# A change to a kernel

A Trainium2 kernel in raw Bass. Each change is traced through the code before it is run; then its result is given, and at the end why.

## The inputs

From the reference program:

~~~python
D_MODEL = 2048
BATCH = 1
SEQ = 256
DEPTH = 1
DEC_BATCH = 8
DEC_SEQ = 1
PAST_LEN = 2048
PAGE_SIZE = 128
N_HEADS = 8
HEAD_DIM = 64
V_DIM = 2 * HEAD_DIM
ATTN_QK_WIDTH = N_HEADS * 2 * HEAD_DIM
ATTN_V_WIDTH = N_HEADS * V_DIM
SSM_WIDTH = D_MODEL // 2
SSM_GROUP = 16
N_GROUPS = SSM_WIDTH // SSM_GROUP
STATE_DIM = 64
D_FF = 5504
CONV_W = 3
NUM_BUCKETS = 32
MAX_EXACT = NUM_BUCKETS // 2
MAX_DISTANCE = 128
Q_BLOCK = 128
LN_EPS = 1e-5
NEG_INF = -1e30
Q_END = ATTN_QK_WIDTH
K_END = 2 * ATTN_QK_WIDTH
V_END = K_END + ATTN_V_WIDTH
U_END = V_END + SSM_WIDTH
GA_END = U_END + D_MODEL
IN_WIDTH = GA_END + D_MODEL
kernel_name = 'diffattn_s5_gated_convffn_deepnorm_step'
~~~

The reference program's inputs, by name, type and shape:

~~~text
x_prompt: float32 [1, 256, 2048]
x_sample: float32 [8, 1, 2048]
cache_k: float32 [1, 160, 128, 8, 2, 64]
cache_v: float32 [1, 160, 128, 8, 128]
state_ssm_re: float32 [1, 8, 64, 64]
state_ssm_im: float32 [1, 8, 64, 64]
state_conv: float32 [1, 8, 2, 11008]
page_table: int32 [8, 16]
rel_bias: float32 [32, 8]
w_in: float32 [1, 2048, 8192]
lambda_q1: float32 [1, 64]
lambda_k1: float32 [1, 64]
lambda_q2: float32 [1, 64]
lambda_k2: float32 [1, 64]
subln_g: float32 [1, 128]
ssm_a_re: float32 [1, 64, 64]
ssm_a_im: float32 [1, 64, 64]
ssm_log_dt: float32 [1, 64]
ssm_b_re: float32 [1, 64, 64, 16]
ssm_b_im: float32 [1, 64, 64, 16]
ssm_c_re: float32 [1, 64, 16, 64]
ssm_c_im: float32 [1, 64, 16, 64]
ssm_d: float32 [1, 1024]
w_glu: float32 [1, 1024, 1024]
w_proj_attn: float32 [1, 1024, 2048]
w_proj_ssm: float32 [1, 1024, 2048]
w_out: float32 [1, 2048, 2048]
ln1_g: float32 [1, 2048]
ln1_b: float32 [1, 2048]
w_up: float32 [1, 2048, 11008]
conv_w: float32 [1, 3, 11008]
conv_b: float32 [1, 11008]
w_down: float32 [1, 5504, 2048]
ln2_g: float32 [1, 2048]
ln2_b: float32 [1, 2048]
~~~

## The kernel

This version passes the check below. Parts that the changes do not touch are left out, as marked.

~~~python
from contextlib import ExitStack
import numpy as np
import concourse.bass as bass
from concourse import mybir
ALU = mybir.AluOpType
ACT = mybir.ActivationFunctionType
AX = mybir.AxisListType
F32 = mybir.dt.float32
I32 = mybir.dt.int32
P = 128
D = 2048
T = 256
B = 8
N = T + B
H = 8
HD = 64
PAGES = 16
POOL_PAGES = 160
KW = H * 2 * HD
SW = 1024
G = 64
S = 64
C = 16
PAIRS = G // 2
FF = 5504
FT = FF // P
KT = D // P
HT = SW // P
NB = 32
SLOTS = 4
DOWN_A = 22
DOWN_B = FT - DOWN_A
ALPHA = 2.0 ** 0.25
EPS = 1e-5
LAM_INIT = 0.2
MASK = -1e30
PI = float(np.pi)
TWO_PI_DOWN = 6.2831845
MEAN_SHIFT = 1.0 / D
TOEP = 383
OH_TOEP, OH_PAGE, OH_NEW = 0, 384, 384 + PAGES * P
OH_COLS = OH_NEW + B * P
# ... lines 43 to 60 left out
def wait(eng, sem, value):
    if isinstance(value, int) and value <= 0:
        return
    eng.wait_ge(sem, value)
class Chain:
    def __init__(self, eng, sem):
        self.eng, self.sem, self.base, self.n = eng, sem, 0, 0
    def did(self, ins):
        ins.then_inc(self.sem, 1)
        self.n += 1
        return self.n
    def wait(self, n=None):
        wait(self.eng, self.sem, self.base + (self.n if n is None else n))
    def enter(self, i, first, per):
        self.outer, self.per = self.base + self.n, per
        self.base, self.n = self.outer + (i - first) * per, 0
    def leave(self, turns):
        assert self.n == self.per, (self.n, self.per)
        self.base, self.n = self.outer + turns * self.per, 0
def build(nc, a, out, scratch):
    with ExitStack() as ctx:
        def sb(name, cols, dt=F32, rows=P):
            return ctx.enter_context(nc.sbuf_tensor(name, [rows, cols], dt))
        def sem(name):
            return ctx.enter_context(nc.semaphore(name))
        w_in, w_glu, w_pa, w_ps, w_out, w_up, w_down = (
            a[name][0] for name in ("w_in", "w_glu", "w_proj_attn", "w_proj_ssm", "w_out", "w_up", "w_down"))
        ring = sb("weight_ring", SLOTS * KT * P)
        xt = sb("x_t", KT * N)
        big = sb("big", FT * N)
        gd = sb("gates_or_down", SLOTS * DOWN_A * P)
        mm = sb("matrices_or_merged", KT * N)
        att = sb("att", H * N)
        yg = sb("ssm_y", HT * N)
        c_rows = sb("c_rows", 2 * HT * P)
        conv_state = sb("conv_state_t", 2 * FT * 2 * B)
        conv_par = sb("conv_par", 4 * 2 * FT)
        par_rows = sb("parameter_rows", 4 * P)
        ln_par = sb("ln_par", 4 * KT)
        kv_new = sb("kv_new", 2 * KW)
        q_s = sb("q_sample", H * B)
        x0_rows = sb("x0_rows", 4 * P)
        x0 = sb("x0", 4 * P)
        xf = sb("x_final", 2 * 9 * PAIRS)
        ln_rows = xf[:, 0:4 * P]
        ident = sb("ident", P)
        ones = sb("ones", P)
        mean_w = sb("mean_w", P)
        v_mean_w = sb("v_mean_w", P)
        small = sb("small", 592)
        bias_pg = sb("bias_pages", PAGES * H)
        bias_nw = sb("bias_new", B * H)
        scan_par = sb("scan_par", 7 * PAIRS)
        score, prob = mm[:, KW:KW + 272], mm[:, KW + 272:KW + 544]
        page_no = sb("page_numbers", B * PAGES, I32, rows=1)
        multiples_i = q_s[:, 0:32].bitcast(I32)
        bank = [ctx.enter_context(nc.psum_tensor(f"bank{i}", [P, 512], F32)) for i in range(8)]
        def slot(j, kt):
            return ring[:, (j * KT + kt) * P:(j * KT + kt + 1) * P]
        def slot3(j, k0, k1):
            return ring[:, (j * KT + k0) * P:(j * KT + k1) * P].rearrange("p (k m) -> p k m", m=P)
        def down_slot(j, kt):
            return gd[:, (j * DOWN_A + kt) * P:(j * DOWN_A + kt + 1) * P]
        def xtile(k):
            return xt[:, k * N:(k + 1) * N]
        x3 = xt[:, :].rearrange("p (k n) -> p k n", n=N)
# ... lines 127 to 130 left out
        q_all = big[:, 10 * KW:11 * KW]
        st_rows = gd[0:2 * B, 0:2 * FF]
        k_new, v_new = kv_new[:, 0:KW], kv_new[:, KW:2 * KW]
        gate = gd[:, 0:2 * KT * N]
        merged = mm
        diag_q = mm[:, 0:KW]
        o_rows = c_rows[0:16, 0:KW]
        hid = big
        def cutter(tensor, start, end):
            at = [start]
            def cut(cols):
                at[0] += cols
                assert at[0] <= end
                return tensor[:, at[0] - cols:at[0]]
            return cut
        gcut = cutter(gd, 0, SLOTS * DOWN_A * P)
        bias = gcut(H * 384)
        u_all = gcut(HT * N)
        q_t, k_t, v_t, u_t = gcut(N), gcut(N), gcut(N), gcut(N)
# ... lines 150 to 159 left out
        mst = bcut(512)
        ang = bcut(2048)
        MT = mm[:, 0:HT * 512].rearrange("p (t c) -> p t c", t=HT)
        fcut = cutter(att, 0, H * N)
        acc = [fcut(N) for _ in range(4)]
        th = [fcut(N) for _ in range(2)]
        up10 = fcut(40)
        up_rows = yg[0:10, 0:512]
        cent_sq = c_rows[:, 0:4 * N]
        std_sb = yg[:, 512:512 + N]
        def sems(*names):
            return [sem(n) for n in names]
        ring_in = sems(*(f"weights_in{j}" for j in range(SLOTS)))
        down_in = sems(*(f"down_in{j}" for j in range(4)))
        k_in = sems(*(f"k_in{j}" for j in range(4)))
        v_in = sems(*(f"v_in{j}" for j in range(4)))
        xs_in, tab_in, par_in, st_in = sems("x_in", "table_in", "params_in", "state_in")
        rows_in, b_in, c_in, x0_in, page_in = sems("scan_rows_in", "b_in", "c_in", "x0_in", "pages_in")
        toep_out, toep_in = sems("toeplitz_out", "toeplitz_in")
        kv_stored, out_stored, upr_stored, y_stored = sems("kv_stored", "out_stored", "up_rows_stored", "y_stored")
# ... lines 180 to 185 left out
        slot_done, z_read, zv_read = sems("m_tiles_done", "m_tiles_read_by_act", "m_tiles_read_by_dve")
# ... lines 187 to 201 left out
        sq_ready, ms_done, root_ready, att_ready, glu_t, ssm_ready, merged_ready, r_ready = sems(
            "squares_ready", "mean_squares", "roots_ready", "att_ready", "glu_tanh", "ssm_ready", "merged_ready",
            "residual_ready")
        mean_done, cent_ready, csq_ready, var_done, std_ready, norm_ready, h_ready = sems(
            "mean_done", "centred", "centred_squares", "var_done", "std_ready", "normalised", "h_ready")
        tap0, tap_done, th_ready, th_used, hid_ready = sems("tap0", "taps_done", "tanh_ready", "tanh_used", "hidden_ready")
        upt_done, upt_read, down_used, yt_done, yt_read = sems(
            "up_rows_transposed", "up_rows_copied", "down_slots_used", "y_transposed", "y_copied")
        block = ctx.enter_context(nc.Block())
        L1, L2 = 4 * H, 8 * H
        GLU, PROJ, OUT = L2 + HT, L2 + HT + KT, L2 + HT + 2 * KT
        UP = OUT + 2 * FT
        @block.sync
        def _(sp):
            def load_slot(n, j, *parts):
                wait(sp, slot_done, n - SLOTS + 1)
                k0 = 0
                for w, rows, col in parts:
                    src = w[0:rows, bass.ds(col, P)].rearrange("(k p) m -> p k m", p=P)
                    sp.dma_start(slot3(j, k0, k0 + rows // P), src).then_inc(ring_in[j], 16)
                    k0 += rows // P
# ... lines 223 to 319 left out
            with sp.Fori(0, HT // 4) as i:
                for j in range(4):
                    load_slot(L2 + 4 * i + j, j, (w_glu, SW, i * 4 * P + j * P))
            with sp.Fori(0, KT // 4) as i:
                for j in range(4):
                    load_slot(GLU + 4 * i + j, j, (w_pa, SW, i * 4 * P + j * P), (w_ps, SW, i * 4 * P + j * P))
            with sp.Fori(0, KT // 4) as i:
                for j in range(4):
                    load_slot(PROJ + 4 * i + j, j, (w_out, D, i * 4 * P + j * P))
            def load_up(n, pairs):
                for q in range(pairs):
                    load_slot(OUT + 4 * n + 2 * q, 2 * q, (w_up, D, n * 2 * P + q * P))
                    load_slot(OUT + 4 * n + 2 * q + 1, 2 * q + 1, (w_up, D, FF + n * 2 * P + q * P))
            def store_up(n, pairs):
                sp.wait_ge(upt_read, n + 1)
                for v in range(2):
                    rows = up_rows.rearrange("r (q v m) -> r v q m", q=2, v=2)[:, v, 0:pairs, :]
                    cols = bass.ds(v * FF + n * 2 * P, pairs * P)
                    sp.dma_start(out["conv_prompt"][:, cols].rearrange("r (q m) -> r q m", m=P),
                                 rows[0:2]).then_inc(upr_stored, 16)
                    sp.dma_start(out["conv_sample"][0, :, 1, cols].rearrange("r (q m) -> r q m", m=P),
                                 rows[2:10]).then_inc(upr_stored, 16)
            load_up(0, 2)
            with sp.Fori(1, FT // 2) as n:
                load_up(n, 2)
                store_up(n - 1, 2)
            load_up(FT // 2, 1)
            store_up(FT // 2 - 1, 2)
            def load_down(n):
                for m in range(2):
                    for h, (k0, k1) in enumerate(((0, DOWN_A), (DOWN_A, FT))):
                        j = 2 * m + h
                        wait(sp, down_used, 4 * n + j - 3)
                        dst = gd[:, j * DOWN_A * P:(j * DOWN_A + k1 - k0) * P].rearrange("p (k m) -> p k m", m=P)
                        src = w_down[k0 * P:k1 * P, bass.ds(n * 2 * P + m * P, P)].rearrange("(k p) m -> p k m", p=P)
                        sp.dma_start(dst, src).then_inc(down_in[j], 16)
            load_down(0)
            store_up(FT // 2, 1)
            with sp.Fori(1, KT // 2) as n:
                load_down(n)
            for c in range(3):
                sp.wait_ge(yt_read, 4 * c + 4)
                rows = big[:, c * D:(c + 1) * D]
                if c < 2:
# ... lines 364 to 435 left out
                                          bass.bass_isa.ReduceOp.max).then_inc(gmax_ready, 1)
            for b in range(B):
                score_products(b)
        @block.tensor
        def _(pe):
            def transpose(dst, src):
                k = src.shape[0]
                return pe.transpose(dst, src, ident[0:k, 0:k])
# ... lines 444 to 507 left out
            def m_tile(j, dst, arrived, rhs):
                pe.wait_ge(ring_in[j], arrived)
                k_tiles = len(rhs)
                for k in range(k_tiles):
                    last = pe.matmul(dst[:, 0:N], slot(j, k), rhs[k], start=(k == 0), stop=(k == k_tiles - 1))
                last.then_inc(slot_done, 1)
# ... lines 514 to 670 left out
                for j in range(4):
                    pe.wait_ge(z_read, L2 + 4 * i + j - 1)
                    m_tile(j, bank[j % 2], 16 * (2 * H + i + 1), y_tiles)
            branch_tiles = ([att[:, k * N:(k + 1) * N] for k in range(HT)], [big[:, k * N:(k + 1) * N] for k in range(HT)])
            pe.wait_ge(z_read, GLU)
            pe.wait_ge(att_ready, 1)
            pe.wait_ge(ssm_ready, HT)
            def proj(i):
                for j in range(4):
                    wait(pe, zv_read, 4 * i + j - 1)
                    pe.wait_ge(ring_in[j], 16 * (2 * H + 2) + 32 * (i + 1))
                    for s in range(2):
                        for k in range(HT):
                            last = pe.matmul(bank[2 * s + j % 2][:, 0:N], slot(j, s * HT + k), branch_tiles[s][k],
                                             start=(k == 0), stop=(k == HT - 1))
                    last.then_inc(slot_done, 1)
            proj(0)
            with pe.Fori(1, 4) as i:
                proj(i)
            def mean_tile(n):
                return pe.matmul(bank[6][:, 0:N], mean_w[:, :], xtile(n), start=(n == 0), stop=(n == KT - 1))
            out_base = 16 * (2 * H + 2) + 32 * 4
            for n in range(KT):
                j = n % 4
                pe.wait_ge(zv_read, KT + n - 1)
                pe.wait_ge(ring_in[j], out_base + 16 * (n // 4 + 1))
                for k in range(KT):
                    if n == 0:
                        pe.wait_ge(merged_ready, k + 1)
                    last = pe.matmul(bank[n % 2][:, 0:N], slot(j, k), merged[:, k * N:(k + 1) * N],
                                     start=(k == 0), stop=(k == KT - 1))
                last.then_inc(slot_done, 1)
                if n:
                    pe.wait_ge(zv_read, KT + n)
                    mean_tile(n - 1)
            pe.wait_ge(zv_read, 2 * KT)
            mean_tile(KT - 1).then_inc(mean_done, 1)
            def variance(ln):
                for n in range(KT):
                    if n % 4 == 0:
                        pe.wait_ge(csq_ready, 4 * ln + n // 4 + 1)
                    last = pe.matmul(bank[7][:, 0:N], mean_w[:, :], big[:, n * N:(n + 1) * N], start=(n == 0),
                                     stop=(n == KT - 1))
                last.then_inc(var_done, 1)
            variance(0)
            up_base = out_base + 16 * 4
            def up_rows_out(n, pairs):
                pe.wait_ge(tap0, 4 * n + 2 * pairs)
                wait(pe, upt_read, n)
                for t in range(2 * pairs):
                    last = transpose(bank[4][0:10, t * P:(t + 1) * P], up10[:, t * 10:(t + 1) * 10])
                last.then_inc(upt_done, 1)
            def up(n, pairs, first=False):
                for t in range(2 * pairs):
                    pe.wait_ge(zv_read, 2 * KT + (0 if first else 4 * (n - 1) + t + 1))
                    pe.wait_ge(ring_in[t], up_base + 16 * (n + 1))
                    for k in range(KT):
                        if first and t == 0:
                            pe.wait_ge(h_ready, k + 1)
                        last = pe.matmul(bank[t][:, 0:N], slot(t, k), xtile(k), start=(k == 0), stop=(k == KT - 1))
                    last.then_inc(slot_done, 1)
                    if t == 0 and not first:
                        up_rows_out(n - 1, 2)
            up(0, 2, True)
            with pe.Fori(1, FT // 2) as n:
                up(n, 2)
            up(FT // 2, 1)
            down_base = 2 * KT + 2 * FT
            for n in range(KT):
                i, m = n // 2, n % 2
                pe.wait_ge(zv_read, down_base + max(0, n - 1))
                for h, (k0, k1) in enumerate(((0, DOWN_A), (DOWN_A, FT))):
                    pe.wait_ge(down_in[2 * m + h], 16 * (i + 1))
                    for k in range(k0, k1):
                        if n == 0:
                            pe.wait_ge(hid_ready, k + 1)
                        last = pe.matmul(bank[n % 2][:, 0:N], down_slot(2 * m + h, k - k0), hid[:, k * N:(k + 1) * N],
                                         start=(k == 0), stop=(k == FT - 1))
                    last.then_inc(down_used, 1)
                if n == 0:
                    up_rows_out(FT // 2, 1)
                if n:
                    pe.wait_ge(zv_read, down_base + n)
                    mean_tile(n - 1)
            pe.wait_ge(zv_read, down_base + KT)
# ... lines 756 to 768 left out
        def _(act):
# ... lines 770 to 901 left out
            for h in range(H):
                act.wait_ge(ms_done, h + 1)
                act.activation(sq[:, h * N:(h + 1) * N], bank[4 + h % 4][:, 0:N], ACT.Sqrt,
                               bias=small[:, 5:6]).then_inc(root_ready, 1)
            for j in range(HT):
                act.wait_ge(slot_done, L2 + j + 1)
                wait(act, ssm_ready, j - 1)
                act.activation(big[:, 4352 + (j % 2) * N:4352 + (j % 2 + 1) * N], bank[j % 2][:, 0:N], ACT.Tanh,
                               scale=0.25).then_inc(z_read, 1)
            def norm(ln):
                for g in range(4):
                    act.wait_ge(cent_ready, 4 * ln + g + 1)
                    act.activation(big[:, 4 * g * N:4 * (g + 1) * N], xt[:, 4 * g * N:4 * (g + 1) * N],
                                   ACT.Square).then_inc(csq_ready, 1)
                act.wait_ge(var_done, ln + 1)
                act.activation(std_sb, bank[7][:, 0:N], ACT.Sqrt, bias=small[:, 6:7]).then_inc(std_ready, 1)
                for k in range(KT):
                    act.wait_ge(norm_ready, 4 * ln + k // 4 + 1)
                    act.activation(xtile(k), xtile(k), ACT.Identity, scale=ln_par[:, 32 * ln + k:32 * ln + k + 1],
                                   bias=ln_par[:, 32 * ln + 16 + k:32 * ln + 17 + k]).then_inc(h_ready, 1)
            norm(0)
            def par(w, tile):
                return conv_par[:, bass.ds(w * 2 * FT + tile, 1)]
            def up_rows_copy(n, pairs):
                act.wait_ge(upt_done, n + 1)
                wait(act, upr_stored, 64 * n)
                copy(up_rows[:, 0:2 * pairs * P], bank[4][0:10, 0:2 * pairs * P]).then_inc(upt_read, 1)
            def up(n, pairs, first=False):
                for q in range(pairs):
                    wait(act, hid_ready, 2 * (n - 1) + q + 1)
                    for v in range(2):
                        t = 2 * q + v
                        tile = 2 * n + q + v * FT
                        act.wait_ge(slot_done, OUT + 4 * n + t + 1)
                        act.activation(acc[t], bank[t][:, 0:N], ACT.Identity, scale=par(2, tile), bias=par(3, tile))
                        if t == 0:
                            wait(act, upt_done, n)
                        copy(up10[:, t * 10:(t + 1) * 10], bank[t][:, T - 2:N]).then_inc(tap0, 1)
                    if q == 0 and not first:
                        up_rows_copy(n - 1, 2)
                    act.wait_ge(tap_done, 4 * n + 2 * q + 1)
                    act.activation(th[q], acc[2 * q], ACT.Tanh, scale=0.5).then_inc(th_ready, 1)
            up(0, 2, True)
            with act.Fori(1, FT // 2) as n:
                up(n, 2)
            up(FT // 2, 1)
            up_rows_copy(FT // 2, 1)
            norm(1)
        @block.vector
        def _(dve):
            ch = Chain(dve, dve_c)
            def row(k):
                return yg[0:PAIRS, k * P:(k + 1) * P]
            def link(ins):
                ch.did(ins)
                ch.wait()
# ... lines 958 to 1055 left out
                def par(k):
                    return scan_par[:, bass.ds(k * PAIRS + n, 1)]
# ... lines 1058 to 1208 left out
            sq = big[:, 2 * KW + 64:2 * KW + 64 + H * N]
            dve.wait_ge(root_ready, H)
            link(dve.reciprocal(sq, sq))
            dve.scalar_tensor_tensor(att[:, :], att[:, :], small[:, 30:31], sq, ALU.mult, ALU.mult).then_inc(att_ready, 1)
            for j in range(HT):
                dve.wait_ge(z_read, L2 + j + 1)
                dve.scalar_tensor_tensor(big[:, j * N:(j + 1) * N], big[:, 4352 + (j % 2) * N:4352 + (j % 2 + 1) * N],
                                         1.0, yg[:, j * N:(j + 1) * N], ALU.add, ALU.mult).then_inc(ssm_ready, 1)
            def merge(i):
                for j in range(4):
                    n = 4 * i + j
                    one, two = (big[:, 5000 + k * 2 * N + (j % 2) * N:5000 + k * 2 * N + (j % 2 + 1) * N] for k in range(2))
                    wait(dve, merged_ready, n - 1)
                    dve.wait_ge(slot_done, GLU + n + 1)
                    n1 = ch.did(dve.scalar_tensor_tensor(one, gate[:, bass.ds(n * N, N)], 1.0, bank[j % 2][:, 0:N],
                                                         ALU.add, ALU.mult))
                    dve.scalar_tensor_tensor(two, gate[:, bass.ds((KT + n) * N, N)], 1.0, bank[2 + j % 2][:, 0:N],
                                             ALU.add, ALU.mult).then_inc(zv_read, 1)
                    ch.wait(n1)
                    dve.wait_ge(zv_read, n + 1)
                    dve.scalar_tensor_tensor(merged[:, bass.ds(n * N, N)], two, 0.25, one, ALU.mult, ALU.add
                                             ).then_inc(merged_ready, 1)
            merge(0)
            with dve.Fori(1, 4) as i:
                ch.enter(i, 1, 4)
                merge(i)
            ch.leave(3)
            def residual(n, j, done, count):
                dve.wait_ge(done, count)
                tile = xt[:, bass.ds(n * N, N)]
                dve.scalar_tensor_tensor(tile, tile, 2 * ALPHA, bank[j % 2][:, 0:N], ALU.mult, ALU.add).then_inc(zv_read, 1)
            def norm(ln):
                dve.wait_ge(mean_done, ln + 1)
                for g in range(4):
                    c3 = x3[:, 4 * g:4 * g + 4, :]
                    dve.tensor_tensor(c3, c3, bank[6][:, 0:N].unsqueeze(1).to_broadcast([P, 4, N]),
                                      ALU.subtract).then_inc(cent_ready, 1)
                dve.wait_ge(std_ready, ln + 1)
                link(dve.reciprocal(std_sb, std_sb))
                for g in range(4):
                    c3 = x3[:, 4 * g:4 * g + 4, :]
                    dve.tensor_tensor(c3, c3, std_sb.unsqueeze(1).to_broadcast([P, 4, N]), ALU.mult).then_inc(norm_ready, 1)
            with dve.Fori(0, KT // 4) as n:
                for j in range(4):
                    residual(4 * n + j, j, slot_done, PROJ + 4 * n + j + 1)
            norm(0)
            state3 = conv_state[:, :].rearrange("p (t b i) -> p t b i", b=B, i=2)
            def up(n, pairs):
                for q in range(pairs):
                    for v in range(2):
                        t = 2 * q + v
                        tile = 2 * n + q + v * FT
                        y, ps = acc[t], bank[t]
                        def par(w):
                            return conv_par[:, bass.ds(w * 2 * FT + tile, 1)]
                        def old(i):
                            return state3[:, bass.ds(tile, 1), :, i].rearrange("p o b -> p (o b)")
                        dve.wait_ge(tap0, 4 * n + t + 1)
                        n1 = ch.did(dve.scalar_tensor_tensor(y[:, 1:T], ps[:, 0:T - 1], par(1), y[:, 1:T], ALU.mult, ALU.add))
                        n2 = ch.did(dve.scalar_tensor_tensor(y[:, T:N], old(1), par(1), y[:, T:N], ALU.mult, ALU.add))
                        ch.wait(n1)
                        dve.scalar_tensor_tensor(y[:, 2:T], ps[:, 0:T - 2], par(0), y[:, 2:T], ALU.mult, ALU.add
                                                 ).then_inc(zv_read, 1)
                        ch.wait(n2)
                        dve.scalar_tensor_tensor(y[:, T:N], old(0), par(0), y[:, T:N], ALU.mult, ALU.add
                                                 ).then_inc(tap_done, 1)
                    dve.wait_ge(th_ready, 2 * n + q + 1)
                    link(dve.scalar_tensor_tensor(th[q], th[q], 1.0, acc[2 * q], ALU.add, ALU.mult))
                    dve.wait_ge(tap_done, 4 * n + 2 * q + 2)
                    dve.tensor_tensor(hid[:, bass.ds((2 * n + q) * N, N)], th[q], acc[2 * q + 1], ALU.mult
                                      ).then_inc(hid_ready, 1)
            up(0, 2)
            with dve.Fori(1, FT // 2) as n:
                ch.enter(n, 1, 10)
                up(n, 2)
            ch.leave(FT // 2 - 1)
            up(FT // 2, 1)
            with dve.Fori(0, KT // 4) as n:
                for j in range(4):
                    residual(4 * n + j, j, down_used, 8 * n + 2 * j + 2)
            norm(1)
            for c in range(3):
                rows = min(P, N - c * P)
# ... lines 1292 to 1296 left out
_OUTS = [
# ... lines 1298 to 1310 left out
def kernel(**inputs):
# ... lines 1312 to 1317 left out
    for name, array in named.items():
        arrays[f"in_{name}"] = array
        args[name] = nc.dram_tensor(f"in_{name}", array.shape, mybir.dt.from_np(array.dtype), kind="ExternalInput").ap()
    for name, shape, _ in _OUTS:
        outs[name] = nc.dram_tensor(f"out_{name}", shape, F32, kind="ExternalOutput").ap()
    scratch = nc.dram_tensor("toeplitz_rows", (H, P, 384), F32, kind="Internal").ap()
# ... lines 1324 to 1327 left out
~~~

## The check

Each version is built for the chip and then run in the instruction-level simulator with its race detector on. The run must end, and the outputs must be finite and agree with the reference within bounds. A version can fail by a data race, a semaphore race, a deadlock, NaN or inf, wrong values, a read of memory that it has not written, or a refusal by the build. The simulator fills memory that was never written with NaN and refuses most reads of bytes that still belong to an earlier tile.

## Change 1, to the kernel above

~~~diff
--- before.py
+++ after.py
@@ -7,6 +7,7 @@
 AX = mybir.AxisListType
 F32 = mybir.dt.float32
 I32 = mybir.dt.int32
+F32R = mybir.dt.float32r
 P = 128
 D = 2048
 T = 256
@@ -28,8 +29,7 @@
 HT = SW // P
 NB = 32
 SLOTS = 4
-DOWN_A = 22
-DOWN_B = FT - DOWN_A
+DOWN_PARTS = ((0, 16), (16, 32), (32, FT))
 ALPHA = 2.0 ** 0.25
 EPS = 1e-5
 LAM_INIT = 0.2
@@ -86,41 +86,55 @@
         w_in, w_glu, w_pa, w_ps, w_out, w_up, w_down = (
             a[name][0] for name in ("w_in", "w_glu", "w_proj_attn", "w_proj_ssm", "w_out", "w_up", "w_down"))
         ring = sb("weight_ring", SLOTS * KT * P)
-        xt = sb("x_t", KT * N)
-        big = sb("big", FT * N)
-        gd = sb("gates_or_down", SLOTS * DOWN_A * P)
-        mm = sb("matrices_or_merged", KT * N)
-        att = sb("att", H * N)
-        yg = sb("ssm_y", HT * N)
-        c_rows = sb("c_rows", 2 * HT * P)
         conv_state = sb("conv_state_t", 2 * FT * 2 * B)
         conv_par = sb("conv_par", 4 * 2 * FT)
-        par_rows = sb("parameter_rows", 4 * P)
         ln_par = sb("ln_par", 4 * KT)
-        kv_new = sb("kv_new", 2 * KW)
-        q_s = sb("q_sample", H * B)
-        x0_rows = sb("x0_rows", 4 * P)
-        x0 = sb("x0", 4 * P)
-        xf = sb("x_final", 2 * 9 * PAIRS)
-        ln_rows = xf[:, 0:4 * P]
         ident = sb("ident", P)
         ones = sb("ones", P)
         mean_w = sb("mean_w", P)
         v_mean_w = sb("v_mean_w", P)
         small = sb("small", 592)
+        page_no = sb("page_numbers", B * PAGES, I32, rows=1)
+        def overlay(*parts):
+            with ExitStack() as stage:
+                placed = [stage.enter_context(nc.sbuf_tensor(name, [P, cols], F32)) for name, cols in parts]
+            return [t for t, (name, _) in zip(placed, parts) if not name.startswith("skip")]
+        GATES = 2 * KT * N
+        s_lo, m_hi, m_lo, a_hi, w_hi, a_lo, w_lo, s_hi = overlay(
+            ("skip_x_gates", KT * N + GATES), ("ssm_lo", HT * N), ("skip1", 704), ("merged_hi", KT * N),
+            ("merged_lo", KT * N), ("att_hi", HT * N), ("skip2", 888), ("weights_hi", 2 * KT * P), ("skip3", 32),
+            ("att_lo", HT * N), ("skip4", HT * N), ("weights_lo", 2 * KT * P), ("ssm_hi", HT * N))
+        h_hi, hid_hi, hid_lo, h_lo, late = overlay(
+            ("h_hi", KT * N), ("hidden_hi", FT * N), ("hidden_lo", FT * N), ("skip5", 4136), ("h_lo", KT * N),
+            ("skip_weights_lo", 2 * KT * P), ("ffn_scratch", 2144))
+        xt = sb("x_t", KT * N)
+        gd = sb("gates", 11264)
+        big = sb("big", FT * N)
+        mm = sb("matrices", KT * N)
+        att = sb("att", H * N)
+        yg = sb("ssm_y", HT * N)
+        c_rows = sb("c_rows", 2 * HT * P)
+        kv_new = sb("kv_new", 2 * KW)
+        par_rows = sb("parameter_rows", 4 * P)
+        x0_rows = sb("x0_rows", 4 * P)
+        x0 = sb("x0", 4 * P)
+        xf = sb("x_final", 2 * 9 * PAIRS)
+        q_s = sb("q_sample", H * B)
+        scan_par = sb("scan_par", 7 * PAIRS)
         bias_pg = sb("bias_pages", PAGES * H)
         bias_nw = sb("bias_new", B * H)
-        scan_par = sb("scan_par", 7 * PAIRS)
+        ln_rows = xf[:, 0:4 * P]
         score, prob = mm[:, KW:KW + 272], mm[:, KW + 272:KW + 544]
-        page_no = sb("page_numbers", B * PAGES, I32, rows=1)
         multiples_i = q_s[:, 0:32].bitcast(I32)
         bank = [ctx.enter_context(nc.psum_tensor(f"bank{i}", [P, 512], F32)) for i in range(8)]
         def slot(j, kt):
             return ring[:, (j * KT + kt) * P:(j * KT + kt + 1) * P]
         def slot3(j, k0, k1):
             return ring[:, (j * KT + k0) * P:(j * KT + k1) * P].rearrange("p (k m) -> p k m", m=P)
-        def down_slot(j, kt):
-            return gd[:, (j * DOWN_A + kt) * P:(j * DOWN_A + kt + 1) * P]
+        def rounded(t, k, width=N):
+            return t[:, k * width:(k + 1) * width].bitcast(F32R)
+        def weight(t, m, k):
+            return rounded(t, (m % 2) * KT + k, P)
         def xtile(k):
             return xt[:, k * N:(k + 1) * N]
         x3 = xt[:, :].rearrange("p (k n) -> p k n", n=N)
@@ -131,11 +145,9 @@
         q_all = big[:, 10 * KW:11 * KW]
         st_rows = gd[0:2 * B, 0:2 * FF]
         k_new, v_new = kv_new[:, 0:KW], kv_new[:, KW:2 * KW]
-        gate = gd[:, 0:2 * KT * N]
-        merged = mm
+        gate = gd[:, 0:GATES]
         diag_q = mm[:, 0:KW]
         o_rows = c_rows[0:16, 0:KW]
-        hid = big
         def cutter(tensor, start, end):
             at = [start]
             def cut(cols):
@@ -143,7 +155,7 @@
                 assert at[0] <= end
                 return tensor[:, at[0] - cols:at[0]]
             return cut
-        gcut = cutter(gd, 0, SLOTS * DOWN_A * P)
+        gcut = cutter(gd, 0, 11264)
         bias = gcut(H * 384)
         u_all = gcut(HT * N)
         q_t, k_t, v_t, u_t = gcut(N), gcut(N), gcut(N), gcut(N)
@@ -160,17 +172,18 @@
         mst = bcut(512)
         ang = bcut(2048)
         MT = mm[:, 0:HT * 512].rearrange("p (t c) -> p t c", t=HT)
-        fcut = cutter(att, 0, H * N)
+        fcut = cutter(late, 0, 2144)
         acc = [fcut(N) for _ in range(4)]
         th = [fcut(N) for _ in range(2)]
         up10 = fcut(40)
-        up_rows = yg[0:10, 0:512]
-        cent_sq = c_rows[:, 0:4 * N]
-        std_sb = yg[:, 512:512 + N]
+        up_rows = fcut(512)[0:10]
+        std_sb = acc[0]
+        h_tmp = [acc[1], acc[2], acc[3], th[0]]
         def sems(*names):
             return [sem(n) for n in names]
+        wh_ready, wh_used, wl_ready, hn_ready = sems("weights_hi_ready", "weights_hi_used", "weights_lo_ready",
+                                                     "h_unsplit_ready")
         ring_in = sems(*(f"weights_in{j}" for j in range(SLOTS)))
-        down_in = sems(*(f"down_in{j}" for j in range(4)))
         k_in = sems(*(f"k_in{j}" for j in range(4)))
         v_in = sems(*(f"v_in{j}" for j in range(4)))
         xs_in, tab_in, par_in, st_in = sems("x_in", "table_in", "params_in", "state_in")
@@ -205,16 +218,20 @@
         mean_done, cent_ready, csq_ready, var_done, std_ready, norm_ready, h_ready = sems(
             "mean_done", "centred", "centred_squares", "var_done", "std_ready", "normalised", "h_ready")
         tap0, tap_done, th_ready, th_used, hid_ready = sems("tap0", "taps_done", "tanh_ready", "tanh_used", "hidden_ready")
-        upt_done, upt_read, down_used, yt_done, yt_read = sems(
-            "up_rows_transposed", "up_rows_copied", "down_slots_used", "y_transposed", "y_copied")
+        upt_done, upt_read, yt_done, yt_read = sems(
+            "up_rows_transposed", "up_rows_copied", "y_transposed", "y_copied")
         block = ctx.enter_context(nc.Block())
         L1, L2 = 4 * H, 8 * H
         GLU, PROJ, OUT = L2 + HT, L2 + HT + KT, L2 + HT + 2 * KT
         UP = OUT + 2 * FT
+        SPLIT_UP, SPLIT_DOWN = OUT - GLU, UP - GLU
         @block.sync
         def _(sp):
-            def load_slot(n, j, *parts):
-                wait(sp, slot_done, n - SLOTS + 1)
+            def load_slot(n, j, *parts, split=False):
+                if split:
+                    sp.wait_ge(wl_ready, n - SLOTS - GLU + 1)
+                else:
+                    wait(sp, slot_done, n - SLOTS + 1)
                 k0 = 0
                 for w, rows, col in parts:
                     src = w[0:rows, bass.ds(col, P)].rearrange("(k p) m -> p k m", p=P)
@@ -320,16 +337,20 @@
             with sp.Fori(0, HT // 4) as i:
                 for j in range(4):
                     load_slot(L2 + 4 * i + j, j, (w_glu, SW, i * 4 * P + j * P))
+            def load_proj(i, split=True):
+                for j in range(4):
+                    load_slot(GLU + 4 * i + j, j, (w_pa, SW, i * 4 * P + j * P), (w_ps, SW, i * 4 * P + j * P),
+                              split=split)
+            load_proj(0, False)
+            with sp.Fori(1, KT // 4) as i:
+                load_proj(i)
             with sp.Fori(0, KT // 4) as i:
                 for j in range(4):
-                    load_slot(GLU + 4 * i + j, j, (w_pa, SW, i * 4 * P + j * P), (w_ps, SW, i * 4 * P + j * P))
-            with sp.Fori(0, KT // 4) as i:
-                for j in range(4):
-                    load_slot(PROJ + 4 * i + j, j, (w_out, D, i * 4 * P + j * P))
+                    load_slot(PROJ + 4 * i + j, j, (w_out, D, i * 4 * P + j * P), split=True)
             def load_up(n, pairs):
                 for q in range(pairs):
-                    load_slot(OUT + 4 * n + 2 * q, 2 * q, (w_up, D, n * 2 * P + q * P))
-                    load_slot(OUT + 4 * n + 2 * q + 1, 2 * q + 1, (w_up, D, FF + n * 2 * P + q * P))
+                    load_slot(OUT + 4 * n + 2 * q, 2 * q, (w_up, D, n * 2 * P + q * P), split=True)
+                    load_slot(OUT + 4 * n + 2 * q + 1, 2 * q + 1, (w_up, D, FF + n * 2 * P + q * P), split=True)
             def store_up(n, pairs):
                 sp.wait_ge(upt_read, n + 1)
                 for v in range(2):
@@ -345,18 +366,14 @@
                 store_up(n - 1, 2)
             load_up(FT // 2, 1)
             store_up(FT // 2 - 1, 2)
-            def load_down(n):
-                for m in range(2):
-                    for h, (k0, k1) in enumerate(((0, DOWN_A), (DOWN_A, FT))):
-                        j = 2 * m + h
-                        wait(sp, down_used, 4 * n + j - 3)
-                        dst = gd[:, j * DOWN_A * P:(j * DOWN_A + k1 - k0) * P].rearrange("p (k m) -> p k m", m=P)
-                        src = w_down[k0 * P:k1 * P, bass.ds(n * 2 * P + m * P, P)].rearrange("(k p) m -> p k m", p=P)
-                        sp.dma_start(dst, src).then_inc(down_in[j], 16)
-            load_down(0)
+            with sp.Fori(0, KT // 4) as i:
+                for o in range(12):
+                    k0, k1 = DOWN_PARTS[o % 3]
+                    j = (UP + o) % SLOTS
+                    sp.wait_ge(wl_ready, i * 12 + SPLIT_DOWN + o - SLOTS + 1)
+                    src = w_down[k0 * P:k1 * P, bass.ds(i * 4 * P + o // 3 * P, P)].rearrange("(k p) m -> p k m", p=P)
+                    sp.dma_start(slot3(j, 0, k1 - k0), src).then_inc(ring_in[j], 16)
             store_up(FT // 2, 1)
-            with sp.Fori(1, KT // 2) as n:
-                load_down(n)
             for c in range(3):
                 sp.wait_ge(yt_read, 4 * c + 4)
                 rows = big[:, c * D:(c + 1) * D]
@@ -436,6 +453,21 @@
                                           bass.bass_isa.ReduceOp.max).then_inc(gmax_ready, 1)
             for b in range(B):
                 score_products(b)
+            def low(m, off, k_tiles):
+                pool.wait_ge(wh_ready, m + 1)
+                pool.wait_ge(slot_done, GLU + m - 1)
+                cols = slice((off % 2) * KT * P, (off % 2) * KT * P + k_tiles * P)
+                pool.tensor_tensor(w_lo[:, cols].bitcast(F32R), slot3(off % SLOTS, 0, k_tiles).rearrange("p k m -> p (k m)"),
+                                   w_hi[:, cols], ALU.subtract).then_inc(wl_ready, 1)
+            with pool.Fori(0, SPLIT_DOWN // 4) as i:
+                for j in range(4):
+                    low(4 * i + j, j, KT)
+            for j in range(SPLIT_DOWN % 4):
+                low(SPLIT_DOWN - SPLIT_DOWN % 4 + j, j, KT)
+            with pool.Fori(0, KT // 4) as i:
+                for o in range(12):
+                    k0, k1 = DOWN_PARTS[o % 3]
+                    low(12 * i + SPLIT_DOWN + o, SPLIT_DOWN + o, k1 - k0)
         @block.tensor
         def _(pe):
             def transpose(dst, src):
@@ -671,35 +703,41 @@
                 for j in range(4):
                     pe.wait_ge(z_read, L2 + 4 * i + j - 1)
                     m_tile(j, bank[j % 2], 16 * (2 * H + i + 1), y_tiles)
-            branch_tiles = ([att[:, k * N:(k + 1) * N] for k in range(HT)], [big[:, k * N:(k + 1) * N] for k in range(HT)])
+            def products(m, off, sums):
+                pe.wait_ge(wh_ready, m + 1)
+                for dst, k0, highs, lows, start, _, ready in sums:
+                    for k in range(len(highs)):
+                        if ready is not None:
+                            pe.wait_ge(*ready(k))
+                        pe.matmul(dst[:, 0:N], weight(w_hi, off, k0 + k), highs[k], start=start and k == 0, stop=False)
+                        last = pe.matmul(dst[:, 0:N], weight(w_hi, off, k0 + k), lows[k], start=False, stop=False)
+                last.then_inc(wh_used, 1)
+                pe.wait_ge(wl_ready, m + 1)
+                for dst, k0, highs, _, _, stop, _ in sums:
+                    for k in range(len(highs)):
+                        last = pe.matmul(dst[:, 0:N], weight(w_lo, off, k0 + k), highs[k], start=False,
+                                         stop=stop and k == len(highs) - 1)
+                last.then_inc(slot_done, 1)
+            def tiles(t, k0, k1):
+                return [rounded(t, k) for k in range(k0, k1)]
+            branches = [(tiles(a_hi, 0, HT), tiles(a_lo, 0, HT)), (tiles(s_hi, 0, HT), tiles(s_lo, 0, HT))]
             pe.wait_ge(z_read, GLU)
             pe.wait_ge(att_ready, 1)
             pe.wait_ge(ssm_ready, HT)
             def proj(i):
                 for j in range(4):
                     wait(pe, zv_read, 4 * i + j - 1)
-                    pe.wait_ge(ring_in[j], 16 * (2 * H + 2) + 32 * (i + 1))
-                    for s in range(2):
-                        for k in range(HT):
-                            last = pe.matmul(bank[2 * s + j % 2][:, 0:N], slot(j, s * HT + k), branch_tiles[s][k],
-                                             start=(k == 0), stop=(k == HT - 1))
-                    last.then_inc(slot_done, 1)
+                    products(4 * i + j, j, [(bank[2 * s + j % 2], s * HT, *branches[s], True, True, None) for s in range(2)])
             proj(0)
             with pe.Fori(1, 4) as i:
                 proj(i)
             def mean_tile(n):
                 return pe.matmul(bank[6][:, 0:N], mean_w[:, :], xtile(n), start=(n == 0), stop=(n == KT - 1))
-            out_base = 16 * (2 * H + 2) + 32 * 4
+            m_parts = tiles(m_hi, 0, KT), tiles(m_lo, 0, KT)
             for n in range(KT):
-                j = n % 4
                 pe.wait_ge(zv_read, KT + n - 1)
-                pe.wait_ge(ring_in[j], out_base + 16 * (n // 4 + 1))
-                for k in range(KT):
-                    if n == 0:
-                        pe.wait_ge(merged_ready, k + 1)
-                    last = pe.matmul(bank[n % 2][:, 0:N], slot(j, k), merged[:, k * N:(k + 1) * N],
-                                     start=(k == 0), stop=(k == KT - 1))
-                last.then_inc(slot_done, 1)
+                products(KT + n, n, [(bank[n % 2], 0, *m_parts, True, True,
+                                      (lambda k: (merged_ready, k + 1)) if n == 0 else None)])
                 if n:
                     pe.wait_ge(zv_read, KT + n)
                     mean_tile(n - 1)
@@ -713,7 +751,7 @@
                                      stop=(n == KT - 1))
                 last.then_inc(var_done, 1)
             variance(0)
-            up_base = out_base + 16 * 4
+            h_parts = tiles(h_hi, 0, KT), tiles(h_lo, 0, KT)
             def up_rows_out(n, pairs):
                 pe.wait_ge(tap0, 4 * n + 2 * pairs)
                 wait(pe, upt_read, n)
@@ -723,12 +761,8 @@
             def up(n, pairs, first=False):
                 for t in range(2 * pairs):
                     pe.wait_ge(zv_read, 2 * KT + (0 if first else 4 * (n - 1) + t + 1))
-                    pe.wait_ge(ring_in[t], up_base + 16 * (n + 1))
-                    for k in range(KT):
-                        if first and t == 0:
-                            pe.wait_ge(h_ready, k + 1)
-                        last = pe.matmul(bank[t][:, 0:N], slot(t, k), xtile(k), start=(k == 0), stop=(k == KT - 1))
-                    last.then_inc(slot_done, 1)
+                    products(4 * n + SPLIT_UP + t, t, [(bank[t], 0, *h_parts, True, True,
+                                                        (lambda k: (h_ready, k + 1)) if first and t == 0 else None)])
                     if t == 0 and not first:
                         up_rows_out(n - 1, 2)
             up(0, 2, True)
@@ -737,18 +771,13 @@
             up(FT // 2, 1)
             down_base = 2 * KT + 2 * FT
             for n in range(KT):
-                i, m = n // 2, n % 2
                 pe.wait_ge(zv_read, down_base + max(0, n - 1))
-                for h, (k0, k1) in enumerate(((0, DOWN_A), (DOWN_A, FT))):
-                    pe.wait_ge(down_in[2 * m + h], 16 * (i + 1))
-                    for k in range(k0, k1):
-                        if n == 0:
-                            pe.wait_ge(hid_ready, k + 1)
-                        last = pe.matmul(bank[n % 2][:, 0:N], down_slot(2 * m + h, k - k0), hid[:, k * N:(k + 1) * N],
-                                         start=(k == 0), stop=(k == FT - 1))
-                    last.then_inc(down_used, 1)
-                if n == 0:
-                    up_rows_out(FT // 2, 1)
+                for part, (k0, k1) in enumerate(DOWN_PARTS):
+                    m = SPLIT_DOWN + 3 * n + part
+                    products(m, m, [(bank[n % 2], 0, tiles(hid_hi, k0, k1), tiles(hid_lo, k0, k1), part == 0, part == 2,
+                                     (lambda k: (hid_ready, k0 + k + 1)) if n == 0 else None)])
+                    if n == 0 and part == 0:
+                        up_rows_out(FT // 2, 1)
                 if n:
                     pe.wait_ge(zv_read, down_base + n)
                     mean_tile(n - 1)
@@ -903,11 +932,21 @@
                 act.wait_ge(ms_done, h + 1)
                 act.activation(sq[:, h * N:(h + 1) * N], bank[4 + h % 4][:, 0:N], ACT.Sqrt,
                                bias=small[:, 5:6]).then_inc(root_ready, 1)
+            def high(g, off, branch=False, k_tiles=KT):
+                g, j = g + off // SLOTS, off % SLOTS
+                base = 16 * (2 * H + 2)
+                act.wait_ge(ring_in[j], (g + 1) * 32 + base if branch else (g + 1) * 16 + base + 16 * 4)
+                wait(act, wh_used, 4 * g + j - 1)
+                wait(act, wl_ready, 4 * g + j - 1)
+                act.activation(w_hi[:, (j % 2) * KT * P:(j % 2) * KT * P + k_tiles * P].bitcast(F32R),
+                               slot3(j, 0, k_tiles).rearrange("p k m -> p (k m)"), ACT.Copy).then_inc(wh_ready, 1)
             for j in range(HT):
                 act.wait_ge(slot_done, L2 + j + 1)
                 wait(act, ssm_ready, j - 1)
                 act.activation(big[:, 4352 + (j % 2) * N:4352 + (j % 2 + 1) * N], bank[j % 2][:, 0:N], ACT.Tanh,
                                scale=0.25).then_inc(z_read, 1)
+                if j >= HT - 2:
+                    high(0, j - HT + 2, True)
             def norm(ln):
                 for g in range(4):
                     act.wait_ge(cent_ready, 4 * ln + g + 1)
@@ -917,8 +956,21 @@
                 act.activation(std_sb, bank[7][:, 0:N], ACT.Sqrt, bias=small[:, 6:7]).then_inc(std_ready, 1)
                 for k in range(KT):
                     act.wait_ge(norm_ready, 4 * ln + k // 4 + 1)
-                    act.activation(xtile(k), xtile(k), ACT.Identity, scale=ln_par[:, 32 * ln + k:32 * ln + k + 1],
-                                   bias=ln_par[:, 32 * ln + 16 + k:32 * ln + 17 + k]).then_inc(h_ready, 1)
+                    if ln == 0:
+                        wait(act, h_ready, k - 3)
+                    act.activation(xtile(k) if ln else h_tmp[k % 4], xtile(k), ACT.Identity,
+                                   scale=ln_par[:, 32 * ln + k:32 * ln + k + 1],
+                                   bias=ln_par[:, 32 * ln + 16 + k:32 * ln + 17 + k]).then_inc(h_ready if ln else hn_ready, 1)
+            for j in range(2, 4):
+                high(0, j, True)
+            with act.Fori(1, 4) as g:
+                for j in range(4):
+                    high(g, j, True)
+            with act.Fori(4, 8) as g:
+                for j in range(4):
+                    high(g, j)
+            for j in range(2):
+                high(8, j)
             norm(0)
             def par(w, tile):
                 return conv_par[:, bass.ds(w * 2 * FT + tile, 1)]
@@ -932,6 +984,7 @@
                     for v in range(2):
                         t = 2 * q + v
                         tile = 2 * n + q + v * FT
+                        high(n + 8, t + 2)
                         act.wait_ge(slot_done, OUT + 4 * n + t + 1)
                         act.activation(acc[t], bank[t][:, 0:N], ACT.Identity, scale=par(2, tile), bias=par(3, tile))
                         if t == 0:
@@ -946,6 +999,15 @@
                 up(n, 2)
             up(FT // 2, 1)
             up_rows_copy(FT // 2, 1)
+            first = SPLIT_DOWN // 4
+            def high_down(i, o):
+                k0, k1 = DOWN_PARTS[o % 3]
+                high(3 * i + first, SPLIT_DOWN % 4 + o, k_tiles=k1 - k0)
+            with act.Fori(0, KT // 4 - 1) as i:
+                for o in range(2, 14):
+                    high_down(i, o)
+            for o in range(2, 12):
+                high_down(KT // 4 - 1, o)
             norm(1)
         @block.vector
         def _(dve):
@@ -1209,15 +1271,21 @@
             sq = big[:, 2 * KW + 64:2 * KW + 64 + H * N]
             dve.wait_ge(root_ready, H)
             link(dve.reciprocal(sq, sq))
-            dve.scalar_tensor_tensor(att[:, :], att[:, :], small[:, 30:31], sq, ALU.mult, ALU.mult).then_inc(att_ready, 1)
+            link(dve.scalar_tensor_tensor(att[:, :], att[:, :], small[:, 30:31], sq, ALU.mult, ALU.mult))
+            link(dve.tensor_copy(a_hi[:, :].bitcast(F32R), att[:, :]))
+            dve.tensor_tensor(a_lo[:, :].bitcast(F32R), att[:, :], a_hi[:, :], ALU.subtract).then_inc(att_ready, 1)
+            dve.wait_ge(out_stored, 9 * 16)
             for j in range(HT):
                 dve.wait_ge(z_read, L2 + j + 1)
-                dve.scalar_tensor_tensor(big[:, j * N:(j + 1) * N], big[:, 4352 + (j % 2) * N:4352 + (j % 2 + 1) * N],
-                                         1.0, yg[:, j * N:(j + 1) * N], ALU.add, ALU.mult).then_inc(ssm_ready, 1)
+                cols = slice(j * N, (j + 1) * N)
+                product = big[:, 4352 + (j % 2) * N:4352 + (j % 2 + 1) * N]
+                link(dve.scalar_tensor_tensor(product, product, 1.0, yg[:, cols], ALU.add, ALU.mult))
+                link(dve.tensor_copy(s_hi[:, cols].bitcast(F32R), product))
+                dve.tensor_tensor(s_lo[:, cols].bitcast(F32R), product, s_hi[:, cols], ALU.subtract).then_inc(ssm_ready, 1)
             def merge(i):
                 for j in range(4):
                     n = 4 * i + j
-                    one, two = (big[:, 5000 + k * 2 * N + (j % 2) * N:5000 + k * 2 * N + (j % 2 + 1) * N] for k in range(2))
+                    one, two = (yg[:, k * 2 * N + (j % 2) * N:k * 2 * N + (j % 2 + 1) * N] for k in range(2))
                     wait(dve, merged_ready, n - 1)
                     dve.wait_ge(slot_done, GLU + n + 1)
                     n1 = ch.did(dve.scalar_tensor_tensor(one, gate[:, bass.ds(n * N, N)], 1.0, bank[j % 2][:, 0:N],
@@ -1226,15 +1294,17 @@
                                              ALU.add, ALU.mult).then_inc(zv_read, 1)
                     ch.wait(n1)
                     dve.wait_ge(zv_read, n + 1)
-                    dve.scalar_tensor_tensor(merged[:, bass.ds(n * N, N)], two, 0.25, one, ALU.mult, ALU.add
-                                             ).then_inc(merged_ready, 1)
+                    link(dve.scalar_tensor_tensor(one, two, 0.25, one, ALU.mult, ALU.add))
+                    link(dve.tensor_copy(m_hi[:, bass.ds(n * N, N)].bitcast(F32R), one))
+                    dve.tensor_tensor(m_lo[:, bass.ds(n * N, N)].bitcast(F32R), one, m_hi[:, bass.ds(n * N, N)],
+                                      ALU.subtract).then_inc(merged_ready, 1)
             merge(0)
             with dve.Fori(1, 4) as i:
-                ch.enter(i, 1, 4)
+                ch.enter(i, 1, 12)
                 merge(i)
             ch.leave(3)
-            def residual(n, j, done, count):
-                dve.wait_ge(done, count)
+            def residual(n, j, count):
+                dve.wait_ge(slot_done, count)
                 tile = xt[:, bass.ds(n * N, N)]
                 dve.scalar_tensor_tensor(tile, tile, 2 * ALPHA, bank[j % 2][:, 0:N], ALU.mult, ALU.add).then_inc(zv_read, 1)
             def norm(ln):
@@ -1250,8 +1320,13 @@
                     dve.tensor_tensor(c3, c3, std_sb.unsqueeze(1).to_broadcast([P, 4, N]), ALU.mult).then_inc(norm_ready, 1)
             with dve.Fori(0, KT // 4) as n:
                 for j in range(4):
-                    residual(4 * n + j, j, slot_done, PROJ + 4 * n + j + 1)
+                    residual(4 * n + j, j, PROJ + 4 * n + j + 1)
             norm(0)
+            for k in range(KT):
+                dve.wait_ge(hn_ready, k + 1)
+                cols = slice(k * N, (k + 1) * N)
+                link(dve.tensor_copy(h_hi[:, cols].bitcast(F32R), h_tmp[k % 4]))
+                dve.tensor_tensor(h_lo[:, cols].bitcast(F32R), h_tmp[k % 4], h_hi[:, cols], ALU.subtract).then_inc(h_ready, 1)
             state3 = conv_state[:, :].rearrange("p (t b i) -> p t b i", b=B, i=2)
             def up(n, pairs):
                 for q in range(pairs):
@@ -1275,17 +1350,26 @@
                     dve.wait_ge(th_ready, 2 * n + q + 1)
                     link(dve.scalar_tensor_tensor(th[q], th[q], 1.0, acc[2 * q], ALU.add, ALU.mult))
                     dve.wait_ge(tap_done, 4 * n + 2 * q + 2)
-                    dve.tensor_tensor(hid[:, bass.ds((2 * n + q) * N, N)], th[q], acc[2 * q + 1], ALU.mult
+                    hidden = bass.ds((2 * n + q) * N, N)
+                    link(dve.tensor_tensor(th[q], th[q], acc[2 * q + 1], ALU.mult))
+                    link(dve.tensor_copy(hid_hi[:, hidden].bitcast(F32R), th[q]))
+                    dve.tensor_tensor(hid_lo[:, hidden].bitcast(F32R), th[q], hid_hi[:, hidden], ALU.subtract
                                       ).then_inc(hid_ready, 1)
             up(0, 2)
             with dve.Fori(1, FT // 2) as n:
-                ch.enter(n, 1, 10)
+                ch.enter(n, 1, 14)
                 up(n, 2)
             ch.leave(FT // 2 - 1)
             up(FT // 2, 1)
             with dve.Fori(0, KT // 4) as n:
+                ch.enter(n, 0, 4)
                 for j in range(4):
-                    residual(4 * n + j, j, down_used, 8 * n + 2 * j + 2)
+                    tile = bass.ds(4 * n * N + j * N, N)
+                    dve.wait_ge(slot_done, 12 * n + UP + 3 * j + 3)
+                    link(dve.scalar_tensor_tensor(xt[:, tile], h_hi[:, tile], 2 * ALPHA, bank[j % 2][:, 0:N], ALU.mult, ALU.add))
+                    dve.scalar_tensor_tensor(xt[:, tile], h_lo[:, tile], 2 * ALPHA, xt[:, tile], ALU.mult, ALU.add
+                                             ).then_inc(zv_read, 1)
+            ch.leave(KT // 4)
             norm(1)
             for c in range(3):
                 rows = min(P, N - c * P)
~~~

### Trace

1. Hunks in order.
- F32R is added. DOWN_A/B become DOWN_PARTS of 16, 16 and 11 tiles.
- SBUF is re-laid: two overlays are allocated and freed, then `xt`, `gd`, `big`, `mm`, `att` and the rest take the same space.
- Scratch, `up_rows` and `std_sb` are re-pointed; `h_tmp` is new. `wh_ready`, `wh_used`, `wl_ready` and `hn_ready` are new; `down_in` and `down_used` go.
- SP: loads from the second proj group on wait on `wl_ready`; down weights go through the ring.
- GpSimd: `low` writes `w_lo`.
- PE: `products` replaces the proj, out, up and down matmuls.
- ACT: `high` writes `w_hi`, interleaved with z, up and down.
- DVE: hi/lo splits of att, ssm, merged, h and hidden; a new down residual.

2. Space. The bases before the overlay are 8192+1376+344+64+512+592+128 = 11208 columns. The tensors from `xt` to `bias_nw` are 41976. The sum is 53184 columns, 212736 bytes, against about 208 KiB. The Trainium skill's SBUF page gives about 208 KiB usable after the DMA scratch. The old list also adds to 53184, and the overlays end at 41496 and 41528, below 41976. It fits.

3. Overlay offsets. `xt` 0, `gd` 4224, `big` 15488, `mm` 26840, `att` 31064, `yg` 33176, `c_rows` 35288, `kv_new` 37336, `par_rows` 39384. Then `s_lo` is at 12672 (gd 8448 on, past the gates), `m_hi`/`m_lo` at 15488/19712 (big 0..8448), `a_hi` at 23936 (big 8448), `w_hi` at 26936 (mm 96), `a_lo` exactly on `att`, `w_lo` on `c_rows`+`kv_new`, `s_hi` on `par_rows` to `xf`. `h_hi` lies exactly on `xt`, and `hid_lo` ends at 26928, before `w_hi`.

4. Does `m_lo` overwrite tanh products at big 4352? The first merge waits `slot_done, GLU + n + 1`, and PE passed `pe.wait_ge(ssm_ready, HT)` before that, so all products are read. Does `h_hi` destroy `xt` too early? ACT reads `xtile(k)` into `h_tmp` and raises `hn_ready`; DVE waits `hn_ready, k + 1` before writing tile k. `h_tmp[k % 4]` is rewritten only after `wait(act, h_ready, k - 3)`. Both close.

5. Is `s_hi` written while buffers under it are being stored? `dve.wait_ge(out_stored, 9 * 16)` precedes it; which nine stores these are stands in left-out lines. Earlier readers of `kv_new`, `q_all` and the tail of `gd` are also in left-out lines, so those cannot be settled.

6. Buffer reuse. Indices: L2 = 64, GLU = 72, PROJ = 88, OUT = 104, UP = 190, SPLIT_UP = 32, SPLIT_DOWN = 118. `low(m)` waits `slot_done >= 72+m-1`, which means split m-2 is fully multiplied, so the half of `w_lo` is free. `high` for m waits `wh_used >= m-1` and `wl_ready >= m-1`, which frees its half of `w_hi`. SP's load m waits `wl_ready >= m-3`, so m-4 has been read by both ACT and GpSimd. All three counts agree.

7. Slots and parities. Down o=0 uses slot (190+0)%4 = 2; GpSimd uses (118+0)%4 = 2; ACT uses g = 29, j = 2. Last: 118+36+11 = 165, the 48th down part. Tile counts 16, 16, 11 agree among `DOWN_PARTS[o % 3]` on all sides, including o = 12, 13. `products` indexes halves by `off % 2`, consistent with m.

8. Ring counts. Base 16*18 = 288, proj adds 32*4, out 16*4. `high` non-branch at g=4 waits 5*16+288+64 = 432 = 288+128+16. It agrees. For m=118 it waits 30*16+352 = 832 on `ring_in[2]`.

9. What does slot 2 hold before that? 288+128+64 = 480, plus up loads of n = 0..20, 21*16 = 336, gives 816. The last up, n=21 with pairs=1, loads only slots 0 and 1. So 832 needs the first down load, o=0.

10. Order on ACT in `up`. For each v: `high(n + 8, t + 2)`, then slot_done, and only after both v does `up_rows_copy(n - 1, 2)` run. Middle trip n=10: t=0 asks m=74, slot 2 of `load_up(10)`; t=1 asks slot 3 of the same load. SP issues all of `load_up(10)` before `store_up(9)`, so ACT reaches `up_rows_copy(9)`, `upt_read` becomes 10, SP goes on to `load_up(11)`, and the t=2, 3 prefetches are met. This trip runs.

11. Last trip n=21. ACT's t=0 calls `high(29, 2)`, which is m=118, and blocks at `act.wait_ge(ring_in[2], 832)`. SP's program at this point is `load_up(FT // 2, 1)`, then `store_up(FT // 2 - 1, 2)`, then the down loop. `store_up(20)` begins with `sp.wait_ge(upt_read, 21)`.

12. Who raises `upt_read` to 21? `up_rows_copy(n-1)` in `up(n)` brings it to n, so 21 comes from `up_rows_copy(20)` inside ACT's `up(21)`, after both `high(29, 2)` and `high(29, 3)`. Could another load fill slot 2 first? The only remaining load of slot 2 is in the down loop, behind SP's wait. Could an engine wait be bypassed? The Trainium skill's overview gives each engine its own instruction stream with its own program counter, and the PSUM page calls the ScalarE queue strict FIFO; the copy stands behind the blocked activation, and no other engine increments `upt_read`. In the passing code ACT's `up` did not wait on `ring_in`, and the down loads went to `gd`, so this cycle is new.

13. Could `up_rows_copy` be served by an earlier surplus? Trips 1 to 20 give exactly 20 increments; `store_up(19)` takes 20. So SP waits for ACT and ACT waits for SP, independent of timing.

14. Remaining places. PE's `up_rows_out(21, 1)` now sits after part 0 of the first down tile, in bank 4, apart from the open group in bank 0. ACT's final copy needs that part, whose highs 118 and 119 would be prefetched. The chain counts are 12 in merge (4 trips of one + two links), 14 in up (four tap pairs make 8, plus 3 per q) and 4 in down, all equal to `enter`. Operands on GpSimd (`low`) are all SBUF, so the PSUM prohibition is not touched.

15. Weighing. The hidden-line lifetimes of `kv_new`, `q_all` and the `gd` tail could hold a race, but nothing printed shows one. The cycle between `high(29, 2)` on ACT and `store_up(20)` on SP is certain on every schedule. The forecast is a hang at the last up group: `ring_in[2]` stays at 816 against 832, and `upt_read` at 20 against 21.

Verdict before the run: it deadlocks (chance of passing: 4 in 100).

### Result

The version deadlocked.

~~~text
DeadlockException: Deadlock detected!
simulate(): machine quiescent with 14 timeline(s) still parked — deadlock:
  Core 0: ACT waits for SP, SP waits for ACT.
  The program has branches, so an instruction said to be still to come may never run.
  Core 0: ACT is stuck at I-9315 (EventSemaphore, just before kernel.py:941): weights_in2 (Sem106) is 816 and must be >= 832. SP I-2123 (DMACopy, kernel.py:375) would add 16, but comes 8 instructions after I-2103, where SP is stuck; 2 more instructions would add to it.
  Core 0: SP is s
~~~

## Trying a fix

Steps 11 and 12 found this fault. ACT's stop at `weights_in2`, 816 against 832, is `high(29, 2)`. The SP line is cut, but the 832 load follows `store_up(20)`. The repair must let `up_rows_copy(20, 2)` run before either prefetch of that pair.

~~~diff
--- before.py
+++ after.py
@@ -985,5 +985,4 @@
                         t = 2 * q + v
                         tile = 2 * n + q + v * FT
-                        high(n + 8, t + 2)
                         act.wait_ge(slot_done, OUT + 4 * n + t + 1)
                         act.activation(acc[t], bank[t][:, 0:N], ACT.Identity, scale=par(2, tile), bias=par(3, tile))
@@ -993,4 +992,6 @@
                     if q == 0 and not first:
                         up_rows_copy(n - 1, 2)
+                    for t in (2 * q, 2 * q + 1):
+                        high(n + 8, t + 2)
                     act.wait_ge(tap_done, 4 * n + 2 * q + 1)
                     act.activation(th[q], acc[2 * q], ACT.Tanh, scale=0.5).then_inc(th_ready, 1)
~~~

Each pair's own `w_hi` halves are ready before its `slot_done` waits, so PE can finish both tiles. The copy then raises `upt_read` to 21, SP stores and loads the first down parts, and the prefetches of 118 and 119 complete. Order and counts of `high` stay the same. `up_rows_copy(21, 1)` needs only part 0 and the store before it. The new risk is small; the untested down phase and left-out lifetimes weigh more. Chance of passing: 82 in 100.

The patched version passed the check.

The pass confirms that the down phase holds no second fault that the check sees; the patched version was not run on a chip. The patch cures the cycle but moves every prefetch in `up` behind both products of its pair, giving up that overlap. "The repair must let `up_rows_copy(20, 2)` run before either prefetch" is too strong: SP issuing the first two down loads before `store_up(FT // 2 - 1, 2)` would also break it.

## Why change 1 failed

The rule is from the code: two in-order streams each wait for an increment that stands behind the other's wait. Before the change the store order on SP was the same, but ACT's `up` waited on no weight load that stood behind that store, so the copy could always be reached. The hang page of the Trainium skill lists unsatisfiable waits, so a chip would hang too (not run).

The trace in hindsight. The verdict before the run was right. Steps 9, 11 and 12 decided it, and they hold. The message confirms 816 against 832 on `weights_in2` and the two engines. The count at which SP stopped is in the part that is cut off.

Step 14 is false in one detail: "that part, whose highs 118 and 119". Part 0 of the first down tile is m = 118 alone; 119 is part 1. Nothing rests on it.

The other counts recount correctly, among them 53184 columns, splits 118 to 165 and chain totals 12, 14 and 4.

Step 5 rested on left-out lines. The patched version keeps those buffer placements, so its simulator pass shows no fault there; it settles nothing about a chip. Step 15 names no second fault.

To carry over. When a wait is put on an engine ahead of its other duties, go through the first, a middle and the last trip: find which instruction supplies the awaited count, and check that its stream does not first wait, directly or through other engines, for a duty behind the new wait.
